# A change to a kernel

A Trainium2 kernel in raw Bass. Each change is traced through the code before it is run; then its result is given, and at the end why.

## The inputs

From the reference program:

~~~python
D_MODEL = 1024
BATCH = 1
SEQ = 256
DEPTH = 2
N_MIXERS = 2
N_NSA_LAYERS = (DEPTH + 1) // 2
N_HG_LAYERS = DEPTH // 2
EPS = 1e-6
ROPE_THETA = 10000.0
NSA_HEADS = 16
NSA_KV_GROUPS = 4
NSA_HPG = NSA_HEADS // NSA_KV_GROUPS
NSA_HEAD_DIM = D_MODEL // NSA_HEADS
NSA_Q_W = NSA_HEADS * NSA_HEAD_DIM
NSA_KV_W = NSA_KV_GROUPS * NSA_HEAD_DIM
NSA_IN = 2 * NSA_Q_W + 6 * NSA_KV_W + 3 * NSA_HEADS
CMP_BLOCK = 32
CMP_STRIDE = 16
CMP_HIDDEN = 4 * NSA_HEAD_DIM
SEL_BLOCK = 64
SEL_TOPK = 16
WINDOW = 512
NSA_QBLOCK = 128
HG_EXPAND = 128
HG_HEADS = D_MODEL // HG_EXPAND
HG_KDIM = HG_EXPAND
HG_VDIM = D_MODEL // HG_HEADS
HG_K_W = HG_HEADS * HG_KDIM
HG_V_W = HG_HEADS * HG_VDIM
HG_IN = 2 * HG_K_W + 2 * HG_V_W
HG_CHUNK = 64
kernel_name = "nsa_hgrn2_interleaved_hybrid"
_drawn_inputs = setup_inputs
def setup_inputs(seed: int = 0) -> dict:
    key = jax.random.key(seed)
    ks = jax.random.split(key, 16)
    nrm = lambda k, shape: jax.random.normal(k, shape, jnp.float32)
    w = lambda k, shape, fan_in: nrm(k, shape) * fan_in ** -0.5
    hd = NSA_HEAD_DIM
    return {
        "x": nrm(ks[0], (BATCH, SEQ, D_MODEL)),
        "norm_w": 1.0 + 0.01 * nrm(ks[1], (DEPTH, D_MODEL)),
        "nsa_w_in": w(ks[2], (N_NSA_LAYERS, D_MODEL, NSA_IN), D_MODEL),
        "nsa_pe_k": 0.02 * nrm(ks[3], (N_NSA_LAYERS, CMP_BLOCK, hd)),
        "nsa_pe_v": 0.02 * nrm(ks[4], (N_NSA_LAYERS, CMP_BLOCK, hd)),
        "nsa_wk1": w(ks[5], (N_NSA_LAYERS, CMP_BLOCK * hd, CMP_HIDDEN), CMP_BLOCK * hd),
        "nsa_wk2": w(ks[6], (N_NSA_LAYERS, CMP_HIDDEN, hd), CMP_HIDDEN),
        "nsa_wv1": w(ks[7], (N_NSA_LAYERS, CMP_BLOCK * hd, CMP_HIDDEN), CMP_BLOCK * hd),
        "nsa_wv2": w(ks[8], (N_NSA_LAYERS, CMP_HIDDEN, hd), CMP_HIDDEN),
        "nsa_w_out": w(ks[9], (N_NSA_LAYERS, NSA_Q_W, D_MODEL), NSA_Q_W),
        "hg_w_in": w(ks[10], (N_HG_LAYERS, D_MODEL, HG_IN), D_MODEL),
        "hg_lb_logits": 0.5 * nrm(ks[11], (DEPTH, HG_K_W)),
        "hg_norm": 1.0 + 0.01 * nrm(ks[12], (N_HG_LAYERS, HG_V_W)),
        "hg_w_out": w(ks[13], (N_HG_LAYERS, HG_V_W, D_MODEL), HG_V_W),
        "final_norm": 1.0 + 0.01 * nrm(ks[14], (D_MODEL,)),
    }
def setup_inputs(seed=0):
    import zlib
    import numpy as np
    out = dict(_drawn_inputs(seed))
    spreads = {}
    factors = {'norm_w': 6.819,
     'nsa_pe_k': 8.0,
     'nsa_pe_v': 32.893,
     'hg_norm': 60.462,
     'final_norm': 33.144}
    for name, (base, spread) in spreads.items():
        noise = np.random.default_rng([zlib.crc32(name.encode()), seed]).standard_normal(out[name].shape)
        drawn = base * np.exp(spread * noise) if base else spread * noise
        out[name] = __import__('jax').numpy.asarray(drawn.astype(out[name].dtype))
    for name, factor in factors.items():
        out[name] = (out[name] * factor).astype(out[name].dtype)
    return out
~~~

## The kernel

This version passes the check below. Parts that the changes do not touch are left out, as marked.

~~~python
from contextlib import ExitStack
import numpy as np
import concourse.bass as bass
from concourse import mybir
P = 128
D = 1024
S = 256
KT = D // P
TT = S // P
UW = 512
H, G, R, HD = 16, 4, 4, 64
CB, CS, NC, NP_ = 32, 16, 15, 32
CH = 256
HH = 8
EPS = 1e-6
NEG = -1e30
NQ = 4
IDLE = (5, 1)
LEVELS = [1, 2, 4, 8, 16, 32, 64]
F32 = mybir.dt.float32
FR = mybir.dt.float32r
BF16 = mybir.dt.bfloat16
U8 = mybir.dt.uint8
ALU = mybir.AluOpType
ACT = mybir.ActivationFunctionType
AX = mybir.AxisListType
NSA_Q, NSA_KC, NSA_KS, NSA_KW, NSA_GL, NSA_Z = 0, 1024, 1536, 2048, 2560, 2608
UNITS = [("nsa", NSA_KS), ("nsa", NSA_KC), ("nsa", NSA_KW), ("nsa", NSA_Q), ("nsa", NSA_Q + UW),
         ("nsa", NSA_Z), ("nsa", NSA_Z + UW), ("nsa_out", 0), ("nsa_out", UW),
         ("hg", 2048), ("hg", 2560), ("hg", 1024), ("hg", 0), ("hg", 1536), ("hg", 512),
         ("hg", 3072), ("hg", 3584), ("hg_out", 0), ("hg_out", UW)]
U_KS, U_KC, U_KW, U_Q0, U_Q1, U_Z0, U_Z1, U_O0, U_O1 = range(9)
V_V0, V_V1, V_F0, V_Q0, V_F1, V_Q1, V_Z0, V_Z1, V_O0, V_O1 = range(9, 19)
NRAW = 2
NS = 4
S_BANKS = (4, 5, 6, 3)
PT_BANKS = (7, 1)
ITEMS = [(0, gp, 2 * gp + g2, rp, None) for gp in range(2) for rp in range(2) for g2 in range(2)]
ITEMS += [(1, gp, 2 * gp + g2, rp, b) for gp in range(2) for rp in range(2) for b in range(2)
          for g2 in range(2)]
NI = len(ITEMS)
NPAIR = NI // 2
JOBS = [(i, gp) for i in range(2) for gp in range(2)]
PAIR_JOB = [JOBS.index(ITEMS[2 * m][:2]) for m in range(NPAIR)]
JOB_LAST = [max(m for m in range(NPAIR) if PAIR_JOB[m] == j) for j in range(4)]
Z_GROUPS = [("pb", u, m2) for u in (U_Z0, U_Z1) for m2 in range(2)]
Z_BANKS = (2, 3, 2, 0)
Z_LAG = 2
Z_ORDER = [(V_Z0, 0), (V_Z1, 0), (V_Z0, 1), (V_Z1, 1)]
STEPS_L = ["diag"] + LEVELS
BEFORE = (3, 2, 2, 3, 3, 2, 1)
AMONG = (6, 7, 8, 9, 10, 11)
ACT_TURNS = (6, 8, 9, 10, 12, 14, 16, 17, 18, 19, 20, 21)
def schedule():
    out = []
    def add(*step, banks=()):
        out.append((step, tuple(banks)))
    def pa(u, t, bank, slices=range(4)):
        for sl in slices:
            add("pa", u, t, sl, banks=(bank,))
    def pb(u, m2, bank, slices=range(4)):
        for sl in slices:
            add("pb", u, m2, sl, banks=(bank,))
    def stage(j):
        for half in range(2):
            add("stage", j, half, banks=(4 + half,))
# ... lines 67 to 103 left out
    fill += [(("pa", u, 0, sl), 2) for u in (U_O0, U_O1) for sl in range(4)]
    def filler(n):
        for _ in range(n):
            if fill:
                step, bank = fill.pop(0)
                add(*step, banks=(bank,))
    add("cmp2", 1, banks=(6,))
    stage(6)
    filler(BEFORE[0])
    add("sc", 0, banks=(7,))
    filler(BEFORE[1])
    stage(7)
    add("scT", 0, banks=(7,))
    filler(BEFORE[2])
    add("sc", 1, banks=(7,))
    filler(BEFORE[3])
    add("scT", 1, banks=(7,))
    filler(BEFORE[4])
    add("pcT", 0, banks=(7,))
    add("s", 0, banks=(S_BANKS[0],))
    filler(BEFORE[5])
    add("pcT", 1, banks=(1,))
    for n in range(1, NS):
        add("s", n, banks=(S_BANKS[n],))
    filler(BEFORE[6])
    for m in range(NPAIR):
        pair = (2 * m, 2 * m + 1)
        for n in pair:
            add("pt", n, banks=(PT_BANKS[n % 2],))
        for n in pair:
            if n + NS < NI:
                add("s", n + NS, banks=(S_BANKS[n % NS],))
        filler(AMONG.count(m))
        for c2 in range(2):
            if m:
                add("pv", m - 1, c2, banks=(0,))
    for c2 in range(2):
        add("pv", NPAIR - 1, c2, banks=(0,))
    filler(len(fill))
    pa(U_O0, 1, 4)
    pa(U_O1, 1, 5, range(0, 2))
    add("hT", 1, 0, 0, banks=(0,))
# ... lines 146 to 176 left out
    for step, bank in zs:
# ... lines 178 to 190 left out
def bank_key(step):
    if step[0] in ("pa", "pb"):
        return step[:3]
    if step[0] == "pv":
        return ("pv", PAIR_JOB[step[1]])
    return step
SCHEDULE = schedule()
# ... lines 198 to 200 left out
    for n, (step, banks) in enumerate(SCHEDULE):
# ... lines 202 to 211 left out
USES, LAST = bank_uses()
UNIT_FIRST, UNIT_LAST = {}, {}
# ... lines 214 to 217 left out
def split_places():
    places, before = ({}, {}), 0
    for u in range(2, len(UNITS)):
        free, used = UNIT_LAST[u - 2], UNIT_FIRST[u]
        for q in range(NQ):
            before = n = max(before, min(used - 1, free + SPREAD[u][q]))
            assert n < used
            places[0].setdefault(n, []).append((u, q))
            places[1].setdefault(min(used - 1, n + LAG.get(u, 2)), []).append((u, q))
    return places
FIRST_ORDER = (("w", 0), ("h", 0), ("h", 1), ("w", 1), ("h", 2), ("h", 3), ("w", 2), ("w", 3), ("h", 4), ("h", 5), ("w", 4),
               ("h", 6), ("h", 7), ("w", 5), ("w", 6), ("w", 7))
def split_count(u, kk):
    return kk + 1 if u == 0 else KT + NQ * (u - 1) + kk // 2 + 1
SPREAD = {U_KW: (3, 3, 4, 5), U_Q0: (9, 10, 11, 12), U_Q1: (5, 6, 7, 8), U_Z0: (6, 8, 10, 12),
          U_Z1: (3, 4, 9, 11), U_O0: (12, 18, 32, 39), U_O1: (32, 38, 46, 54), V_V0: (0, 0, 0, 2),
          V_V1: (0, 0, 1, 1), V_F0: (0, 0, 0, 0), V_Q0: (0, 0, 1, 3), V_F1: (0, 4, 4, 5),
          V_Q1: (1, 2, 2, 4), V_Z0: (0, 0, 2, 3), V_Z1: (3, 4, 11, 23), V_O0: (0, 3, 5, 8),
          V_O1: (4, 5, 5, 6)}
GATED_LAG = 2
LAG = {U_O0: 4, U_O1: 4}
SPLIT_HI_AT, SPLIT_LO_AT = split_places()
def program(nc, t_in, out):
    with ExitStack() as ctx:
        def sb(name, shape, dt=F32, scope=ctx):
            return scope.enter_context(nc.sbuf_tensor(name, shape, dt))
        raw = sb("raw", [P, NRAW, KT, UW])
# ... lines 245 to 247 left out
        h_hi = sb("h_hi", [P, KT, S], FR)
# ... lines 249 to 251 left out
        ident = sb("ident", [P, P])
# ... lines 253 to 271 left out
        gate = sb("gate", [P, TT, 48])
# ... lines 273 to 279 left out
        v_tok = sb("v_tok", [P, TT, 2, G, HD], F32, nsa)
        kc_pad = sb("kc_pad", [P, 2, G, P], FR, nsa)
        vc_bd = sb("vc_bd", [P, 2, P], F32, nsa)
        zT = sb("zT", [P, KT, S], F32, nsa)
# ... lines 284 to 303 left out
        prob_t = sb("prob_t", [P, 4, 512], F32, att)
        s_c = sb("s_c", [P, TT, 512], F32, att)
        p_ct = s_c
        xn_1 = p_ct[:].rearrange("p i c -> p (i c)")
        cst = sb("cst", [P, 2, 3, 16], F32, att)
        att.close()
        s_ct = prob_t[:, 3]
        nsa.close()
        hg = ExitStack()
        qa = sb("qa", [P, HH, S], F32, hg)
        kb = sb("kb", [P, HH, S], F32, hg)
        fg = sb("fg", [P, HH, S], F32, hg)
        ft = sb("ft", [P, HH, S], F32, hg)
# ... lines 317 to 324 left out
        bank = [ctx.enter_context(nc.psum_tensor(f"bank{b}", [P, 512], F32)) for b in range(8)]
        def sem(name):
            return ctx.enter_context(nc.semaphore(name))
# ... lines 328 to 347 left out
        idents = sem("idents")
# ... lines 349 to 372 left out
        gate_v = sem("gate_v")
        cmp_v = sem("cmp_v")
        cmp_exp = sem("cmp_exp")
        cmp_scaled = sem("cmp_scaled")
# ... lines 377 to 381 left out
        y_hi = sem("y_hi")
# ... lines 383 to 399 left out
        def wait_full(eng, key):
            b, k = USES[key]
            eng.wait_ge(filled[b], k + 1)
        def wait_taken(eng, key):
            b, k = USES[key]
            eng.wait_ge(drained[b], k + 1)
        def taken(key):
            return drained[USES[key][0]]
        def bk(key):
            return bank[USES[key][0]]
        def wait_residual(eng, u, t):
            wait_taken(eng, ("pa", u, t))
            wait_taken(eng, ("pa", u + 1, t))
        def wait_unit_used(eng, u):
            wait_full(eng, bank_key(SCHEDULE[UNIT_LAST[u]][0]))
        def wait_pv(eng, it):
            m = it // 2
            if m == JOB_LAST[PAIR_JOB[m]]:
                wait_full(eng, ("pv", PAIR_JOB[m]))
            else:
                eng.wait_ge(pv_done, m + 1 - sum(j < m for j in JOB_LAST))
        def z_rows(group):
            return zT[:, 2 * group:2 * group + 2].rearrange("p k s -> p (k s)")
        def bc(ap, n, at):
            shape = list(ap.shape)
            return ap.unsqueeze(at).broadcast_to(shape[:at] + [n] + shape[at:])
        def level_totals(s, hh):
            hs = slice(4 * hh, 4 * hh + 4)
            if s == 1:
                return fg[:, hs]
            at = S - 2 * S // s
            return ft[:, hs, at:at + S // s]
        def skipped(lv):
            return LEVELS[lv - 1] if lv and LEVELS[lv - 1] >= 16 else 0
        def totals(s, hh):
            return level_totals(s, hh).rearrange("p h (b u) -> p h b u", u=2)
        def scale_item(pool, it):
            pool.wait_ge(scale_d, it + 1)
            nb = 4 if ITEMS[it][0] == 0 else 2
            v = lambda ap: ap.rearrange("p (a b) -> p a b", a=nb)
            pb_ = prob[:, it % (NS + 1)]
            nc.gpsimd.tensor_tensor(v(pb_), v(pb_), bc(scl[:, it, 0:nb], 512 // nb, 2),
                                    ALU.mult).then_inc(scaled, 1)
        def split_parts(u, q):
            if u not in (U_Z0, U_Z1):
                sl = slice(2 * q, 2 * q + 2)
                return [(w_hi[:, u % 2, sl], raw[:, u % NRAW, sl], w_lo[:, u % 2, sl])]
            tile = lambda w, kk: w[:, u % 2, kk].rearrange("p (r g d) -> p r g d", r=R, d=HD)
            return [(tile(w_hi, kk), raw[:, u % NRAW, kk].rearrange("p (g r d) -> p r g d", r=R, d=HD), tile(w_lo, kk))
                    for kk in (2 * q, 2 * q + 1)]
        CONST_LOADS = [(rope_c[:], t_in["c_rope_c"]), (c_mask[:], t_in["c_mask"]),
                       (c_valid[:], t_in["c_valid"]), (tri, t_in["c_tri"]),
                       (pe_t[:], t_in["pe"]), (lbl[:], t_in["lb"]),
                       (w2[:, 0], t_in["w2k"].rearrange("(c p) d -> p c d", p=P)),
                       (w2[:, 1], t_in["w2v"].rearrange("(c p) d -> p c d", p=P))]
        N_CONST = len(CONST_LOADS)
        STAGE = [(U_KS, 0), (U_KS, 1), (U_KW, 0), (U_KW, 1), (U_Q0, 0), (U_Q0, 1), (U_Q1, 0), (U_Q1, 1)]
        block = ctx.enter_context(nc.Block())
        def load_w1(eng, kv):
            w = t_in["w1" + kv].rearrange("(a j d) h -> a d j h", a=2, d=HD)
            for a in range(2):
                eng.dma_start(w1[a * HD:(a + 1) * HD], w[a]).then_inc(w1_in["kv".index(kv)], 16)
        @block.sync
        def _(sp):
            sp.dma_start(x[:, 0], t_in["x"][0:P, :]).then_inc(x_in[0], 16)
            for u, (kind, col) in enumerate(UNITS):
# ... lines 466 to 477 left out
                if kind == "nsa_out":
                    w = w.rearrange("(gp g2 r d) n -> g2 d gp r n", gp=2, g2=2, r=R)
                    for g2 in range(2):
                        for gp in range(2):
                            sp.dma_start(dst[g2 * HD:(g2 + 1) * HD, gp * R:(gp + 1) * R], w[g2][:, gp]).then_inc(raw_in[u % NRAW], 16)
                    continue
                w = w.rearrange("(k p) n -> p k n", p=P)
# ... lines 485 to 499 left out
        def raw_count(u):
            return 16 * sum(4 if UNITS[m][0] == "nsa_out" else 2 for m in range(u % NRAW, u + 1, NRAW) if m >= NRAW)
        @block.tensor
        def _(pe):
            def mm(o, lhsT, rhs, start, stop):
                return nc.tensor.matmul(o, lhsT, rhs, start=start, stop=stop, skip_group_check=True)
            def parts(u, kk):
                pe.wait_ge(lo_done, split_count(u, kk))
            def act_ready(L, t, u):
                if u in (U_O0, U_O1):
                    pe.wait_ge(y_lo, 2 * t + 2)
                elif u in (V_O0, V_O1):
                    for q in range(2):
                        wait_taken(pe, ("yT", t, q))
                else:
                    for q in range(2 if L else 4):
                        wait_taken(pe, ("hT", L, t, q))
            for n, (step, banks) in enumerate(SCHEDULE):
# ... lines 518 to 629 left out
                elif kind == "sc":
                    i = step[1]
                    wait_taken(pe, ("kcT",))
                    for j in range(4 + i, 8, 2):
                        for half in range(2):
                            wait_taken(pe, ("stage", j, half))
                    for g in range(G):
                        for part in range(2):
                            m = mm(ps[:], kc_pad[:, part, g], q2[:, g * R:(g + 1) * R, i * P:(i + 1) * P],
                                   g == 0 and part == 0, g == G - 1 and part == 1)
                elif kind == "scT":
                    i = step[1]
                    wait_taken(pe, ("sc", i))
                    for r in range(R):
                        m = nc.tensor.transpose(ps[:, r * P:(r + 1) * P], s_ct[:, r * P:(r + 1) * P], ident[:])
                elif kind == "pcT":
                    i = step[1]
                    pe.wait_ge(cmp_scaled, i + 1)
                    for r in range(R):
                        m = nc.tensor.transpose(ps[:, r * P:(r + 1) * P], s_c[:, i, r * P:(r + 1) * P], ident[:])
                elif kind == "s":
                    i, gp, g, rp_, br = ITEMS[step[1]]
                    if step[1] == 0:
                        for half in range(2):
                            wait_taken(pe, ("stage", 7, half))
                        pe.wait_ge(idents, 3)
                    for r2 in range(2):
                        h = g * R + 2 * rp_ + r2
                        for part in range(2):
                            keys = k2[:, part, :, g, 0:P] if i == 0 else k2[:, part, br, g]
                            mm(ps[:, r2 * S:(r2 + 1) * S], q2[:, h, i * P:(i + 1) * P], keys, r2 == 0 and part == 0, False)
                    if i == 0:
# ... lines 662 to 666 left out
                    pe.wait_ge(scaled, it + 1)
                    for c in range(4):
                        m = nc.tensor.transpose(ps[:, c * P:(c + 1) * P], prob[:, it % (NS + 1), c * P:(c + 1) * P], ident[:])
                elif kind == "pv":
                    pair = (2 * step[1], 2 * step[1] + 1)
                    i, gp = ITEMS[pair[0]][:2]
                    if first:
                        wait_taken(pe, ("cmp2", 1))
                        wait_taken(pe, ("pcT", i))
                        mm(ps[:], vc_bd[:, gp], p_ct[:, i], True, False)
                    if step[2] == 0:
                        for it in pair:
                            wait_taken(pe, ("pt", it))
                    c2 = step[2]
                    for it in pair:
                        _, _, g, rp_, br = ITEMS[it]
                        vb, kt = (c2, 0) if i == 0 else (br, c2)
                        o = ps[(g % 2) * HD:(g % 2 + 1) * HD, rp_ * S:(rp_ + 1) * S].rearrange("p (r q) -> p r q", r=2)
                        probs = prob_t[:, it % 4].rearrange("p (r c q) -> p c r q", r=2, c=2)[:, c2]
                        m = mm(o, v_tok[:, kt, vb, g], probs, False, last_of_bank)
                elif kind == "lev":
                    _, lv, hh, c = step
                    if lv == 0:
                        for m2 in range(2):
                            wait_taken(pe, ("pb", (V_Q0, V_Q1)[hh], m2))
                        pe.wait_ge(k_lin, hh + 1)
# ... lines 693 to 731 left out
        HI_KEYS = [step for step, _ in SCHEDULE if step[0] == "yT" or step[:2] == ("hT", 1)]
        def squares(act, norm, t):
            unused = stg[:, 0].rearrange("p c q -> p (c q)") if norm == 0 else xn_1 if (norm, t) == (1, 0) else junk[:]
            nc.scalar.activation(unused, x[:, t], ACT.Square, accum_out=stat[:, norm, 0, t:t + 1]).then_inc(sumsq, 1)
            act.wait_ge(sumsq, TT * norm + t + 1)
            act.wait_ge(eps_set, 1)
            nc.scalar.activation(stat[:, norm, 1, t:t + 1], stat[:, norm, 0, t:t + 1], ACT.Sqrt,
                                 scale=1.0 / D, bias=eps_t[:]).then_inc(root, 1)
        @block.scalar
        def _(act):
            def split_hi(u, quarters=range(NQ)):
                if u >= 2:
                    wait_unit_used(act, u - 2)
                if u >= NRAW:
                    act.wait_ge(raw_in[u % NRAW], raw_count(u))
                for q in quarters:
                    if u == 1:
                        act.wait_ge(second_in[q // 2], 16)
                    for dst, src, _ in split_parts(u, q):
                        m = nc.scalar.activation(dst, src, ACT.Copy)
                    m.then_inc(hi_done, 1)
            def h0_hi_part(t, kk):
                wait_full(act, ("hT", 0, t, kk // 2))
                ps = bk(("hT", 0, t, kk // 2))
                nc.scalar.activation(h_hi[:, kk, t * P:(t + 1) * P], ps[:, kk % 2 * P:(kk % 2 + 1) * P], ACT.Copy,
                                     scale=g_cols[:, kk:kk + 1]).then_inc(h0_hi, 1)
            act.dma_start(ident[:], t_in["ident"]).then_inc(ident_in, 16)
            act.dma_start(g_rows[0:KT], t_in["norm_w"][0].rearrange("(k p) -> k p", p=P)).then_inc(g_cols_in, 16)
            act.wait_ge(eps_set, 1)
            nc.scalar.activation(rsum[:, 0, 0:1], eps_t[:], ACT.Sqrt).then_inc(act_step, 1)
            wait_taken(act, ("gc",))
            for n, (step, _) in enumerate(SCHEDULE):
                kind, key = step[0], bank_key(step)
                if LAST.get(key) == n:
                    ps = bk(key)
                    if step == ("hT", 0, 0, 0):
                        for what, kk in FIRST_ORDER:
                            if what == "h":
                                h0_hi_part(0, kk)
                            else:
                                act.wait_ge(first_in[kk // 2], 16)
                                nc.scalar.activation(w_hi[:, 0, kk], raw[:, 0, kk], ACT.Copy).then_inc(hi_done, 1)
                    elif step == ("hT", 0, 1, 0):
                        for kk in range(KT):
# ... lines 776 to 779 left out
                        split_hi(1)
                        nc.scalar.activation(ident_r[:], ident[:], ACT.Copy).then_inc(idents, 1)
                        nc.scalar.activation(ident_b[:], ident[:], ACT.Copy).then_inc(idents, 1)
                    elif kind == "yT" or (kind == "hT" and step[1] == 1):
                        t, q = (step[2], step[3]) if kind == "hT" else (step[1], step[2])
                        wait_full(act, key)
                        nc.scalar.activation(h_hi[:, 4 * q:4 * q + 4, t * P:(t + 1) * P],
                                             ps[:].rearrange("p (k s) -> p k s", k=4), ACT.Copy).then_inc(taken_hi, 1)
                    elif kind == "pa" and step[1] in (U_KS, U_KW, U_Q0, U_Q1):
                        j = STAGE.index(step[1:3])
                        if j >= 2:
                            wait_full(act, ("stage", j - 2, 1))
                        act.wait_ge(r_sum, j + 1)
                        if step[1] in (U_KS, U_KW):
                            nc.scalar.activation(stg[:, j % 2, 0:4].rearrange("p g (u d) -> p g u d", u=2),
                                                 bc(rp[:, 2, 0:G * HD].rearrange("p (g d) -> p g d", d=HD), 2, 2), ACT.Copy).then_inc(r_hi, 1)
                        else:
                            nc.scalar.activation(stg[:, j % 2, :, 0:HD], rp[:, 2].rearrange("p (h d) -> p h d", d=HD), ACT.Copy).then_inc(r_hi, 1)
                    elif kind == "stage":
                        _, j, half = step
# ... lines 800 to 803 left out
                        else:
                            h0 = 8 * (u - U_Q0) + 4 * half
                            dst = q2[:, h0:h0 + 4, t * P:(t + 1) * P]
                        nc.scalar.activation(dst, ps[:].rearrange("p (k s) -> p k s", k=4), ACT.Copy).then_inc(taken(key), 1)
                    elif kind == "cmp1":
                        if step[1]:
                            wait_full(act, ("cmpT", 0))
                        wait_full(act, key)
                        nc.scalar.activation(hid[:], ps[:, 0:CH], ACT.Copy).then_inc(taken(key), 1)
                        if step[1] == 0:
                            load_w1(act, "v")
# ... lines 815 to 822 left out
                    elif kind == "glT":
                        wait_full(act, key)
                        nc.scalar.activation(gate[:], ps[:, 0:TT * 48].rearrange("p (t c) -> p t c", t=TT), ACT.Copy).then_inc(taken(key), 1)
                    elif kind == "kcT":
                        act.wait_ge(zeros, 3)
# ... lines 828 to 830 left out
                                m = nc.scalar.activation(kc_pad[:, part, g, g * NP_:(g + 1) * NP_],
                                                         ps[:, part * P + g * NP_:part * P + (g + 1) * NP_], ACT.Copy)
                                if part == 1 and g == G - 1:
                                    m.then_inc(taken(key), 1)
                    elif kind == "sc":
                        wait_full(act, key)
                        nc.scalar.activation(s_ct, ps[:], ACT.Copy).then_inc(taken(key), 1)
                        if step[1] == 0:
                            act.wait_ge(lb_v, 1)
                            nc.scalar.activation(lb[:, 1:3], lb[:, 1:3], ACT.Exp).then_inc(lb_e, 1)
                    elif kind == "scT":
                        act.wait_ge(cmp_v, step[1] + 1)
                        nc.scalar.activation(s_c[:, step[1]], s_c[:, step[1]], ACT.Exp).then_inc(cmp_exp, 1)
                    elif kind == "pcT":
                        wait_full(act, key)
                        nc.scalar.activation(p_ct[:, step[1]], ps[:], ACT.Copy).then_inc(taken(key), 1)
                    elif kind == "pt" and step[1] in ACT_TURNS:
                        it = step[1]
                        wait_pv(act, it - 4)
                        wait_full(act, key)
                        nc.scalar.activation(prob_t[:, it % 4], ps[:], ACT.Copy).then_inc(taken(key), 1)
                    elif kind == "s":
                        it = step[1]
                        i = ITEMS[it][0]
                        if it >= NS + 1:
                            wait_full(act, ("pt", it - NS - 1))
                        act.wait_ge(rowmax, it + 1)
                        nb = 4 if i == 0 else 2
# ... lines 859 to 867 left out
                    elif kind == "pa" and step[1] in (V_V0, V_V1):
                        u, t = step[1], step[2]
                        wait_full(act, key)
                        nc.scalar.activation(v_hg[:, t, (u - V_V0) * UW:(u - V_V0 + 1) * UW], ps[:], ACT.Copy).then_inc(taken(key), 1)
                    elif kind == "pb" and step[1] in (V_F0, V_F1, V_Q0, V_Q1):
                        u, m2 = step[1], step[2]
# ... lines 874 to 885 left out
                        wait_full(act, key)
                        sq = fg[:].rearrange("p h s -> p (h s)")[:, o * 512:(o + 1) * 512]
                        nc.scalar.activation(sq, ps[:], ACT.Square).then_inc(o_sq, 1)
                        if hh == 1:
                            act.wait_ge(o_sum, 2 * c + 2)
                            nc.scalar.activation(ostat[:, c, 1], ostat[:, c, 0], ACT.Sqrt, scale=1.0 / P, bias=eps_t[:]).then_inc(o_root, 1)
                    elif kind == "pv":
                        i, gp = JOBS[key[1]]
                        half = (slice(None), slice(4 * gp, 4 * gp + 4), slice(i * P, (i + 1) * P))
                        wait_taken(act, key)
                        nc.scalar.activation(h_hi[half], zT[half], ACT.Copy).then_inc(y_hi, 1)
                    if key == ("pb", U_KC, 1):
                        act.wait_ge(wg_in, 16)
                        nc.scalar.activation(wg_hi[:], wg[:], ACT.Copy).then_inc(wg_hi_d, 1)
                        act.wait_ge(const_in, 16 * N_CONST)
                        nc.scalar.activation(tri_b[:], tri, ACT.Copy).then_inc(idents, 1)
                    if key == ("pb", V_F0, 0):
                        act.wait_ge(levels_in, 16)
                        nc.scalar.activation(l_mask[:].rearrange("p l q -> p (l q)"), l_land, ACT.Copy).then_inc(masks_cast, 1)
                    if key == ("pa", U_O1, 0):
                        wait_residual(act, U_O0, 0)
# ... lines 907 to 920 left out
                        t = step[2]
                        wait_taken(act, key)
                        nc.scalar.activation(junk[:, UW:D], x[:, t, UW:D], ACT.Square, accum_out=st(0)).then_inc(sumsq, 1)
                        act.wait_ge(sumsq, 2 * TT + t + 1)
                        act.wait_ge(act_step, 3 + 2 * t)
                        nc.scalar.activation(st(1), st(0), ACT.Sqrt, scale=1.0 / D, bias=st(4)).then_inc(root, 1)
                for u, q in SPLIT_HI_AT.get(n, []):
                    split_hi(u, [q])
        @block.vector
        def _(dve):
            steps = [0]
            def step_(ins):
                ins.then_inc(vec_step, 1)
                steps[0] += 1
            def settled():
                dve.wait_ge(vec_step, steps[0])
            V = nc.vector
            def split_lo(u, quarters=range(NQ)):
                for q in quarters:
                    dve.wait_ge(hi_done, split_count(u, 2 * q))
                    for hi, src, lo in split_parts(u, q):
                        m = V.tensor_tensor(lo, src, hi.bitcast(F32), ALU.subtract)
                    m.then_inc(lo_done, 1)
            def gated_lo(job):
                i, gp = JOBS[job]
                half = (slice(None), slice(4 * gp, 4 * gp + 4), slice(i * P, (i + 1) * P))
                dve.wait_ge(y_hi, job + 1)
                V.tensor_tensor(h_lo[half], zT[half], h_hi[half].bitcast(F32), ALU.subtract).then_inc(y_lo, 1)
            def norm(nrm, t, dst, g_n, sig):
                dve.wait_ge(root, TT * nrm + t + 1)
                V.reciprocal(stat[:, nrm, 2, t:t + 1], stat[:, nrm, 1, t:t + 1]).then_inc(rstd, 1)
                dve.wait_ge(rstd, TT * nrm + t + 1)
                dve.wait_ge(g_in[g_n], 16)
                V.scalar_tensor_tensor(dst, x[:, t], stat[:, nrm, 2, t:t + 1], g_row[:], ALU.mult, ALU.mult).then_inc(sig, 1)
            def item_scale(it):
                i, gp, g, rp_, br = ITEMS[it]
                nb = 4 if i == 0 else 2
                wait_taken(dve, ("s", it))
                V.reciprocal(rrec[:, it, 0:nb], rsum[:, it, 0:nb]).then_inc(recip_d, 1)
                dve.wait_ge(recip_d, it + 1)
                h0 = g * R + 2 * rp_
                gv = gate[:, i].rearrange("p (h b) -> p h b", b=3)[:, h0:h0 + 2]
                if i == 0:
                    V.tensor_tensor(scl[:, it].rearrange("p (r b) -> p r b", r=2), rrec[:, it].rearrange("p (r b) -> p r b", r=2),
                                    gv[:, :, 1:3], ALU.mult).then_inc(scale_d, 1)
                else:
                    V.tensor_tensor(scl[:, it, 0:2], rrec[:, it, 0:2], gv[:, :, 1 + br], ALU.mult).then_inc(scale_d, 1)
            V.memset(eps_t[:], EPS).then_inc(eps_set, 1)
            V.memset(rp[:, 0, 0:S], 0.0).then_inc(rp_zero, 1)
            V.memset(ones, 1.0).then_inc(ones_set, 1)
            V.memset(flat[HD:P, :, :, :, NC:CS], 0.0).then_inc(flat_zero, 1)
            dve.wait_ge(ident_in, 16)
            V.tensor_tensor(fold[:], ident[:, 0:HD], ident[:, HD:P], ALU.add).then_inc(fold_set, 1)
            wait_full(dve, ("gc",))
            V.tensor_copy(g_cols[:], bk(("gc",))[:, 0:KT]).then_inc(taken(("gc",)), 1)
            wait_taken(dve, ("gc",))
            def h0_lo_part(t, kk):
                hk = ("hT", 0, t, kk // 2)
                dve.wait_ge(h0_hi, KT * t + kk // 2 * 2 + 2)
                part = (slice(None), kk, slice(t * P, (t + 1) * P))
                m = V.scalar_tensor_tensor(h_lo[part], bk(hk)[:, kk % 2 * P:(kk % 2 + 1) * P], g_cols[:, kk:kk + 1],
                                           h_hi[part].bitcast(F32), ALU.mult, ALU.subtract)
                if kk % 2:
                    m.then_inc(taken(hk), 1)
            def rstd_diag(t):
                dve.wait_ge(root, t + 1)
                V.reciprocal(stat[:, 0, 2, t:t + 1], stat[:, 0, 1, t:t + 1]).then_inc(rstd, 1)
                dve.wait_ge(rstd, t + 1)
                dve.wait_ge(ident_in, 16)
                V.tensor_scalar(diag[:, t], ident[:], stat[:, 0, 2, t:t + 1], None, ALU.mult).then_inc(diag_set, 1)
            for n, (step, _) in enumerate(SCHEDULE):
                kind, key = step[0], bank_key(step)
                if LAST.get(key) == n:
# ... lines 994 to 1068 left out
                    elif kind == "pb" and step[1] in (U_Z0, U_Z1):
                        wait_full(dve, key)
                        both = lambda ap: ap.rearrange("p (j s) -> p j s", j=2)
                        V.tensor_tensor(both(z_rows(Z_GROUPS.index(key))), both(ps[:]), bc(rs_row, 2, 1), ALU.mult).then_inc(z_scaled, 1)
                    elif kind == "cmp2" and step[1] == 0:
                        wait_full(dve, key)
                        hf = HD // 2
                        dve.wait_ge(idents, 3)
                        step_(V.tensor_tensor(kcr[:, 0], ps[:, 0:HD], rope_c[:, 0], ALU.mult))
                        step_(V.tensor_tensor(kcr[:, 1, 0:hf], ps[:, hf:HD], rope_c[:, 1, 0:hf], ALU.mult))
# ... lines 1079 to 1085 left out
                        settled()
                        V.tensor_tensor(lo2, bc(kcr[:, 2], 2, 1), hi2.bitcast(F32), ALU.subtract).then_inc(kc_v, 1)
                    elif kind == "cmp2":
                        dve.wait_ge(zeros, 3)
# ... lines 1090 to 1094 left out
                    elif kind == "glT":
                        wait_taken(dve, key)
                        gc = gate[:].rearrange("p t (h b) -> p t h b", b=3)[:, :, :, 0]
                        V.tensor_tensor(gc, gc, bc(c_valid[:], H, 2), ALU.mult).then_inc(gate_v, 1)
                    elif kind == "scT":
                        i = step[1]
                        sc = s_c[:, i].rearrange("p (a n) -> p a n", n=NP_)
                        wait_full(dve, key)
                        V.tensor_tensor(sc, ps[:].rearrange("p (a n) -> p a n", n=NP_), bc(c_mask[:, i], H, 1), ALU.add).then_inc(taken(key), 1)
                        wait_taken(dve, key)
                        step_(V.tensor_reduce(cst[:, i, 0], sc, AX.X, ALU.max, negate=True))
                        settled()
                        V.tensor_tensor(sc, sc, bc(cst[:, i, 0], NP_, 2), ALU.add).then_inc(cmp_v, 1)
                        dve.wait_ge(cmp_exp, i + 1)
                        step_(V.tensor_reduce(cst[:, i, 1], sc, AX.X, ALU.add))
                        settled()
                        step_(V.reciprocal(cst[:, i, 2], cst[:, i, 1]))
                        settled()
                        dve.wait_ge(gate_v, 1)
                        gc = gate[:, i].rearrange("p (g r b) -> p r g b", g=G, b=3)[:, :, :, 0]
                        step_(V.tensor_tensor(cst[:, i, 0].rearrange("p (r g) -> p r g", g=G),
                                              cst[:, i, 2].rearrange("p (r g) -> p r g", g=G), gc, ALU.mult))
                        settled()
                        V.tensor_tensor(sc, sc, bc(cst[:, i, 0], NP_, 2), ALU.mult).then_inc(cmp_scaled, 1)
                    elif kind == "s":
                        it = step[1]
                        nb = 4 if ITEMS[it][0] == 0 else 2
                        wait_full(dve, key)
                        V.tensor_reduce(nmax[:, it, 0:nb], ps[:].rearrange("p (a b) -> p a b", a=nb), AX.X, ALU.max,
                                        negate=True).then_inc(rowmax, 1)
                        if it >= 1:
                            item_scale(it - 1)
                    elif kind == "pt":
# ... lines 1128 to 1130 left out
                        if it not in ACT_TURNS:
                            if it >= 4:
                                wait_pv(dve, it - 4)
                            wait_full(dve, key)
                            V.tensor_copy(prob_t[:, it % 4], ps[:]).then_inc(taken(key), 1)
                    elif kind == "pv":
                        job = key[1]
# ... lines 1138 to 1146 left out
                    elif kind == "pa" and step[1] in (U_O0, U_O1, V_O0, V_O1):
# ... lines 1148 to 1155 left out
                        if u == V_O1:
                            dve.wait_ge(root, TT * 2 + t + 1)
                            V.reciprocal(stat[:, 2, 2, t:t + 1], stat[:, 2, 1, t:t + 1]).then_inc(rstd, 1)
                            dve.wait_ge(rstd, TT * 2 + t + 1)
                            dve.wait_ge(x_g, 2 * t + 2)
# ... lines 1161 to 1171 left out
                    elif kind == "lev":
# ... lines 1173 to 1184 left out
                        if c == 1:
# ... lines 1186 to 1188 left out
                            else:
# ... lines 1190 to 1192 left out
                                else:
                                    dve.wait_ge(qa_up, 2 * (lv - 2) + hh + 1)
                                    dve.wait_ge(ft_up, 7 * hh + lv - 1)
                                V.tensor_tensor(half, half, bc(totals(s, hh)[:, :, :, 0], s, 3), ALU.mult).then_inc(qa_up, 1)
                    elif kind == "cross":
                        hh = step[1]
                        wait_full(dve, key)
                        V.tensor_copy(attx[:, 4 * hh:4 * hh + 4], ps[:].rearrange("p (h t) -> p h t", h=4)).then_inc(taken(key), 1)
                    elif kind == "o":
# ... lines 1202 to 1205 left out
                        dve.wait_ge(o_sq, o + 1)
                        V.tensor_reduce(ostat[:, c, 0, 4 * hh:4 * hh + 4], sq.rearrange("p (h v) -> p h v", h=4), AX.X, ALU.add).then_inc(o_sum, 1)
                        dve.wait_ge(z_g, Z_ORDER.index((V_Z0 + hh, c)) + 1)
                        V.tensor_tensor(ys, ps[:], z_hg[:, c, hh * UW:(hh + 1) * UW], ALU.mult).then_inc(taken(key), 1)
                        if hh == 1:
                            dve.wait_ge(o_root, c + 1)
                            V.reciprocal(ostat[:, c, 2], ostat[:, c, 1]).then_inc(o_rstd, 1)
                            dve.wait_ge(o_rstd, c + 1)
                            for half in range(2):
                                wait_taken(dve, ("o", c, half))
                                y4 = y_hg[:, c, half * UW:(half + 1) * UW].rearrange("p (h v) -> p h v", h=4)
                                V.tensor_tensor(y4, y4, bc(ostat[:, c, 2, 4 * half:4 * half + 4], P, 2), ALU.mult).then_inc(o_norm, 1)
                    if key == ("pa", V_V1, 1):
                        dve.wait_ge(lb_e, 1)
# ... lines 1220 to 1225 left out
                            step_(ins())
                            settled()
                    if key == ("pa", U_O1, 0):
                        norm(1, 0, xn_1, 2, normed)
                    if key == ("pa", U_O1, 1):
                        norm(1, 1, y_hg[:, 1], 2, normed)
                for job in range(3):
                    if n == LAST[("pv", job)] + GATED_LAG:
                        gated_lo(job)
                for group, zk in enumerate(Z_GROUPS):
                    if n == LAST[zk] + Z_LAG:
                        dve.wait_ge(z_tanh, group + 1)
                        V.scalar_tensor_tensor(z_rows(group), bk(zk)[:], 1.0, z_rows(group), ALU.add, ALU.mult).then_inc(taken(zk), 1)
                for u, q in SPLIT_LO_AT.get(n, []):
                    split_lo(u, [q])
        @block.gpsimd
        def _(pool):
            GP = nc.gpsimd
            row = lambda ap: ap.unsqueeze(0).broadcast_to([P, D])
            GP.memset(hidT[:], 0.0).then_inc(zeros, 1)
            GP.memset(kc_pad[:].bitcast(F32), 0.0).then_inc(zeros, 1)
            GP.memset(vc_bd[:], 0.0).then_inc(zeros, 1)
            for n, (step, _) in enumerate(SCHEDULE):
                kind, key = step[0], bank_key(step)
# ... lines 1250 to 1314 left out
def shape_constants():
    f = np.float32
    half = HD // 2
    inv = (f(10000.0) ** (-np.arange(half, dtype=f) / f(half))).astype(f)
    def table(pos, scale):
        ang = pos.astype(f)[:, None] * inv[None, :]
        co, si = np.cos(ang), np.sin(ang)
        return np.concatenate([co, co], 1) * f(scale), np.concatenate([-si, si], 1) * f(scale)
# ... lines 1323 to 1328 left out
    rope_c = np.tile(np.stack(c, 1), (G, 1, 1)).astype(f)
# ... lines 1330 to 1338 left out
def kernel(x, norm_w, nsa_w_in, nsa_pe_k, nsa_pe_v, nsa_wk1, nsa_wk2, nsa_wv1, nsa_wv2, nsa_w_out,
# ... lines 1340 to 1355 left out
    t_in = {k[3:]: nc.dram_tensor(k, v.shape, mybir.dt.from_np(v.dtype), kind="ExternalInput").ap() for k, v in arrays.items()}
    t_in["ident"] = t_in["c_ident"]
    out = nc.dram_tensor("out", (S, D), F32, kind="ExternalOutput").ap()
# ... lines 1359 to 1362 left out
~~~

## The check

Each version is built for the chip and then run in the instruction-level simulator with its race detector on. The run must end, and the outputs must be finite and agree with the reference within bounds. A version can fail by a data race, a semaphore race, a deadlock, NaN or inf, wrong values, a read of memory that it has not written, or a refusal by the build. The simulator fills memory that was never written with NaN and refuses most reads of bytes that still belong to an earlier tile.

## Change 1, to the kernel above

~~~diff
--- before.py
+++ after.py
@@ -33,7 +33,7 @@
 V_V0, V_V1, V_F0, V_Q0, V_F1, V_Q1, V_Z0, V_Z1, V_O0, V_O1 = range(9, 19)
 NRAW = 2
 NS = 4
-S_BANKS = (4, 5, 6, 3)
+S_BANKS = (6, 3, 4, 5)
 PT_BANKS = (7, 1)
 ITEMS = [(0, gp, 2 * gp + g2, rp, None) for gp in range(2) for rp in range(2) for g2 in range(2)]
 ITEMS += [(1, gp, 2 * gp + g2, rp, b) for gp in range(2) for rp in range(2) for b in range(2)
@@ -44,12 +44,12 @@
 PAIR_JOB = [JOBS.index(ITEMS[2 * m][:2]) for m in range(NPAIR)]
 JOB_LAST = [max(m for m in range(NPAIR) if PAIR_JOB[m] == j) for j in range(4)]
 Z_GROUPS = [("pb", u, m2) for u in (U_Z0, U_Z1) for m2 in range(2)]
-Z_BANKS = (2, 3, 2, 0)
+Z_BANKS = (2, 2, 2, 2)
 Z_LAG = 2
 Z_ORDER = [(V_Z0, 0), (V_Z1, 0), (V_Z0, 1), (V_Z1, 1)]
 STEPS_L = ["diag"] + LEVELS
-BEFORE = (3, 2, 2, 3, 3, 2, 1)
-AMONG = (6, 7, 8, 9, 10, 11)
+AMONG = (0, 1, 2, 3, 4, 4, 5, 5, 6, 6, 7, 7, 12, 14, 16, 18, 20, 22)
+COMPRESSED = {0: ((("pcT", 0), 7),), 4: ((("sc", 1), 7),), 5: ((("scT", 1), 1),), 7: ((("pcT", 1), 1),)}
 ACT_TURNS = (6, 8, 9, 10, 12, 14, 16, 17, 18, 19, 20, 21)
 def schedule():
     out = []
@@ -109,34 +109,25 @@
                 add(*step, banks=(bank,))
     add("cmp2", 1, banks=(6,))
     stage(6)
-    filler(BEFORE[0])
+    filler(3)
+    add("s", 0, banks=(S_BANKS[0],))
+    add("s", 1, banks=(S_BANKS[1],))
     add("sc", 0, banks=(7,))
-    filler(BEFORE[1])
     stage(7)
-    add("scT", 0, banks=(7,))
-    filler(BEFORE[2])
-    add("sc", 1, banks=(7,))
-    filler(BEFORE[3])
-    add("scT", 1, banks=(7,))
-    filler(BEFORE[4])
-    add("pcT", 0, banks=(7,))
-    add("s", 0, banks=(S_BANKS[0],))
-    filler(BEFORE[5])
-    add("pcT", 1, banks=(1,))
-    for n in range(1, NS):
-        add("s", n, banks=(S_BANKS[n],))
-    filler(BEFORE[6])
+    filler(1)
+    add("scT", 0, banks=(1,))
+    add("s", 2, banks=(S_BANKS[2],))
+    add("s", 3, banks=(S_BANKS[3],))
     for m in range(NPAIR):
-        pair = (2 * m, 2 * m + 1)
-        for n in pair:
+        for n in (2 * m, 2 * m + 1):
             add("pt", n, banks=(PT_BANKS[n % 2],))
-        for n in pair:
             if n + NS < NI:
                 add("s", n + NS, banks=(S_BANKS[n % NS],))
-        filler(AMONG.count(m))
-        for c2 in range(2):
-            if m:
-                add("pv", m - 1, c2, banks=(0,))
+            if n >= 2:
+                add("pv", m - 1, n % 2, banks=(0,))
+            for step, bank in COMPRESSED.get(n, ()):
+                add(*step, banks=(bank,))
+            filler(AMONG.count(n))
     for c2 in range(2):
         add("pv", NPAIR - 1, c2, banks=(0,))
     filler(len(fill))
@@ -235,6 +226,8 @@
           V_Q1: (1, 2, 2, 4), V_Z0: (0, 0, 2, 3), V_Z1: (3, 4, 11, 23), V_O0: (0, 3, 5, 8),
           V_O1: (4, 5, 5, 6)}
 GATED_LAG = 2
+CMP_LAG = 2
+GATED_AT = [max(LAST[("pv", job)], LAST[Z_GROUPS[-1]] + job) for job in range(4)]
 LAG = {U_O0: 4, U_O1: 4}
 SPLIT_HI_AT, SPLIT_LO_AT = split_places()
 def program(nc, t_in, out):
@@ -307,7 +300,6 @@
         xn_1 = p_ct[:].rearrange("p i c -> p (i c)")
         cst = sb("cst", [P, 2, 3, 16], F32, att)
         att.close()
-        s_ct = prob_t[:, 3]
         nsa.close()
         hg = ExitStack()
         qa = sb("qa", [P, HH, S], F32, hg)
@@ -453,6 +445,7 @@
                        (w2[:, 0], t_in["w2k"].rearrange("(c p) d -> p c d", p=P)),
                        (w2[:, 1], t_in["w2v"].rearrange("(c p) d -> p c d", p=P))]
         N_CONST = len(CONST_LOADS)
+        STAGED = {0: 4, 4: 6, 8: 7}
         STAGE = [(U_KS, 0), (U_KS, 1), (U_KW, 0), (U_KW, 1), (U_Q0, 0), (U_Q0, 1), (U_Q1, 0), (U_Q1, 1)]
         block = ctx.enter_context(nc.Block())
         def load_w1(eng, kv):
@@ -641,7 +634,7 @@
                     i = step[1]
                     wait_taken(pe, ("sc", i))
                     for r in range(R):
-                        m = nc.tensor.transpose(ps[:, r * P:(r + 1) * P], s_ct[:, r * P:(r + 1) * P], ident[:])
+                        m = nc.tensor.transpose(ps[:, r * P:(r + 1) * P], s_c[:, i, r * P:(r + 1) * P], ident[:])
                 elif kind == "pcT":
                     i = step[1]
                     pe.wait_ge(cmp_scaled, i + 1)
@@ -650,9 +643,10 @@
                 elif kind == "s":
                     i, gp, g, rp_, br = ITEMS[step[1]]
                     if step[1] == 0:
+                        pe.wait_ge(idents, 3)
+                    if step[1] in STAGED:
                         for half in range(2):
-                            wait_taken(pe, ("stage", 7, half))
-                        pe.wait_ge(idents, 3)
+                            wait_taken(pe, ("stage", STAGED[step[1]], half))
                     for r2 in range(2):
                         h = g * R + 2 * rp_ + r2
                         for part in range(2):
@@ -670,10 +664,6 @@
                 elif kind == "pv":
                     pair = (2 * step[1], 2 * step[1] + 1)
                     i, gp = ITEMS[pair[0]][:2]
-                    if first:
-                        wait_taken(pe, ("cmp2", 1))
-                        wait_taken(pe, ("pcT", i))
-                        mm(ps[:], vc_bd[:, gp], p_ct[:, i], True, False)
                     if step[2] == 0:
                         for it in pair:
                             wait_taken(pe, ("pt", it))
@@ -683,7 +673,11 @@
                         vb, kt = (c2, 0) if i == 0 else (br, c2)
                         o = ps[(g % 2) * HD:(g % 2 + 1) * HD, rp_ * S:(rp_ + 1) * S].rearrange("p (r q) -> p r q", r=2)
                         probs = prob_t[:, it % 4].rearrange("p (r c q) -> p c r q", r=2, c=2)[:, c2]
-                        m = mm(o, v_tok[:, kt, vb, g], probs, False, last_of_bank)
+                        m = mm(o, v_tok[:, kt, vb, g], probs, first, False)
+                    if last_of_bank:
+                        wait_taken(pe, ("cmp2", 1))
+                        wait_taken(pe, ("pcT", i))
+                        m = mm(ps[:], vc_bd[:, gp], p_ct[:, i], False, True)
                 elif kind == "lev":
                     _, lv, hh, c = step
                     if lv == 0:
@@ -755,6 +749,12 @@
                 ps = bk(("hT", 0, t, kk // 2))
                 nc.scalar.activation(h_hi[:, kk, t * P:(t + 1) * P], ps[:, kk % 2 * P:(kk % 2 + 1) * P], ACT.Copy,
                                      scale=g_cols[:, kk:kk + 1]).then_inc(h0_hi, 1)
+            def gated_hi(job):
+                i, gp = JOBS[job]
+                half = (slice(None), slice(4 * gp, 4 * gp + 4), slice(i * P, (i + 1) * P))
+                wait_taken(act, ("pv", job))
+                wait_full(act, Z_GROUPS[-1])
+                nc.scalar.activation(h_hi[half], zT[half], ACT.Copy).then_inc(y_hi, 1)
             act.dma_start(ident[:], t_in["ident"]).then_inc(ident_in, 16)
             act.dma_start(g_rows[0:KT], t_in["norm_w"][0].rearrange("(k p) -> k p", p=P)).then_inc(g_cols_in, 16)
             act.wait_ge(eps_set, 1)
@@ -834,7 +834,7 @@
                                     m.then_inc(taken(key), 1)
                     elif kind == "sc":
                         wait_full(act, key)
-                        nc.scalar.activation(s_ct, ps[:], ACT.Copy).then_inc(taken(key), 1)
+                        nc.scalar.activation(s_c[:, step[1]], ps[:], ACT.Copy).then_inc(taken(key), 1)
                         if step[1] == 0:
                             act.wait_ge(lb_v, 1)
                             nc.scalar.activation(lb[:, 1:3], lb[:, 1:3], ACT.Exp).then_inc(lb_e, 1)
@@ -889,11 +889,6 @@
                         if hh == 1:
                             act.wait_ge(o_sum, 2 * c + 2)
                             nc.scalar.activation(ostat[:, c, 1], ostat[:, c, 0], ACT.Sqrt, scale=1.0 / P, bias=eps_t[:]).then_inc(o_root, 1)
-                    elif kind == "pv":
-                        i, gp = JOBS[key[1]]
-                        half = (slice(None), slice(4 * gp, 4 * gp + 4), slice(i * P, (i + 1) * P))
-                        wait_taken(act, key)
-                        nc.scalar.activation(h_hi[half], zT[half], ACT.Copy).then_inc(y_hi, 1)
                     if key == ("pb", U_KC, 1):
                         act.wait_ge(wg_in, 16)
                         nc.scalar.activation(wg_hi[:], wg[:], ACT.Copy).then_inc(wg_hi_d, 1)
@@ -924,6 +919,9 @@
                         act.wait_ge(sumsq, 2 * TT + t + 1)
                         act.wait_ge(act_step, 3 + 2 * t)
                         nc.scalar.activation(st(1), st(0), ACT.Sqrt, scale=1.0 / D, bias=st(4)).then_inc(root, 1)
+                for job in range(4):
+                    if n == GATED_AT[job]:
+                        gated_hi(job)
                 for u, q in SPLIT_HI_AT.get(n, []):
                     split_hi(u, [q])
         @block.vector
@@ -965,6 +963,19 @@
                                     gv[:, :, 1:3], ALU.mult).then_inc(scale_d, 1)
                 else:
                     V.tensor_tensor(scl[:, it, 0:2], rrec[:, it, 0:2], gv[:, :, 1 + br], ALU.mult).then_inc(scale_d, 1)
+            def cmp_probs(i):
+                sc = s_c[:, i].rearrange("p (a n) -> p a n", n=NP_)
+                dve.wait_ge(cmp_exp, i + 1)
+                step_(V.tensor_reduce(cst[:, i, 1], sc, AX.X, ALU.add))
+                settled()
+                step_(V.reciprocal(cst[:, i, 2], cst[:, i, 1]))
+                settled()
+                dve.wait_ge(gate_v, 1)
+                gc = gate[:, i].rearrange("p (g r b) -> p r g b", g=G, b=3)[:, :, :, 0]
+                step_(V.tensor_tensor(cst[:, i, 0].rearrange("p (r g) -> p r g", g=G),
+                                      cst[:, i, 2].rearrange("p (r g) -> p r g", g=G), gc, ALU.mult))
+                settled()
+                V.tensor_tensor(sc, sc, bc(cst[:, i, 0], NP_, 2), ALU.mult).then_inc(cmp_scaled, 1)
             V.memset(eps_t[:], EPS).then_inc(eps_set, 1)
             V.memset(rp[:, 0, 0:S], 0.0).then_inc(rp_zero, 1)
             V.memset(ones, 1.0).then_inc(ones_set, 1)
@@ -1105,17 +1116,6 @@
                         step_(V.tensor_reduce(cst[:, i, 0], sc, AX.X, ALU.max, negate=True))
                         settled()
                         V.tensor_tensor(sc, sc, bc(cst[:, i, 0], NP_, 2), ALU.add).then_inc(cmp_v, 1)
-                        dve.wait_ge(cmp_exp, i + 1)
-                        step_(V.tensor_reduce(cst[:, i, 1], sc, AX.X, ALU.add))
-                        settled()
-                        step_(V.reciprocal(cst[:, i, 2], cst[:, i, 1]))
-                        settled()
-                        dve.wait_ge(gate_v, 1)
-                        gc = gate[:, i].rearrange("p (g r b) -> p r g b", g=G, b=3)[:, :, :, 0]
-                        step_(V.tensor_tensor(cst[:, i, 0].rearrange("p (r g) -> p r g", g=G),
-                                              cst[:, i, 2].rearrange("p (r g) -> p r g", g=G), gc, ALU.mult))
-                        settled()
-                        V.tensor_tensor(sc, sc, bc(cst[:, i, 0], NP_, 2), ALU.mult).then_inc(cmp_scaled, 1)
                     elif kind == "s":
                         it = step[1]
                         nb = 4 if ITEMS[it][0] == 0 else 2
@@ -1229,8 +1229,11 @@
                         norm(1, 0, xn_1, 2, normed)
                     if key == ("pa", U_O1, 1):
                         norm(1, 1, y_hg[:, 1], 2, normed)
+                for i in range(TT):
+                    if n == LAST[("scT", i)] + CMP_LAG:
+                        cmp_probs(i)
                 for job in range(3):
-                    if n == LAST[("pv", job)] + GATED_LAG:
+                    if n == GATED_AT[job] + GATED_LAG:
                         gated_lo(job)
                 for group, zk in enumerate(Z_GROUPS):
                     if n == LAST[zk] + Z_LAG:
~~~

### Trace

1. The diff, in order.
- `S_BANKS` becomes (6,3,4,5) and `Z_BANKS` all 2. `BEFORE` goes, `AMONG` has 18 entries per item, and `COMPRESSED` places pcT 0, sc 1, scT 1 and pcT 1.
- `schedule`: s 0 and s 1 precede sc 0, stage 7 follows sc 0, and pv halves follow single items.
- `CMP_LAG` and `GATED_AT` are new, and alias `s_ct` goes. sc lands in `s_c[:, i]`, and scT reads it there.
- `STAGED` splits the s waits over stages 4, 6 and 7.
- The pv start flags move to the first probability matmuls. The `vc_bd` matmul moves to the end.
- ACT gets `gated_hi` after the step body. DVE gets `cmp_probs` two steps after scT.

2. Filler count. BEFORE summed to 16 and AMONG held 6, which makes 22. Now 3 + 1 + 18 = 22. The printed tail of `fill` has eight output slices. The head is left out (schedule); 16 z slices fit the names and old counts. On that reading z group 0 ends before the items, group 1 takes n=0..3, group 2 n=4,5 and group 3 n=6,7. The first output unit takes n=12,14,16,18, the second n=20,22, and two slices remain after the last pv.

3. Banks 7 and 1. Order on 7: sc 0, pt 0, pcT 0, pt 2, pt 4, sc 1, pt 6. Order on 1: scT 0, pt 1, pt 3, pt 5, scT 1, pt 7, pcT 1, pt 9. No use is split by another. Score banks: `S_BANKS[n % NS]` gives item n+4 the bank of item n. Stage 7 uses 4 and 5 before s 2 and s 3. cmp2 1 on bank 6 precedes s 0. `bank_uses` is partly left out, and the acquire wait is not quoted.

4. Do early scores read unstaged q or k? Items 0..3 have heads 0..7 at tokens 0..127, which is stage 4. Items 4..7 have heads 8..15, stage 6. Items 8 and up need stages 5 and 7. Each half of every stage shares bank 4 or 5, and `drained[b]` is cumulative, so waiting for 4 covers keys 0..3 and waiting for 7 covers 5. sc 0 keeps its own waits on 4 and 6, and sc 1 on 5 and 7.

5. `s_c[:, i]` now has four lives. ACT copies sc; PE scT waits `wait_taken(pe, ("sc", i))`. DVE overwrites after `wait_full(dve, key)`, so the transpose has finished reading. ACT Exp waits `cmp_v`, cmp_probs waits `cmp_exp`, and pcT waits `cmp_scaled`. ACT then writes `p_ct[:, i]` after `wait_full`. Every handover has a wait.

6. Does delayed `cmp_probs` block? For i=0, scT 0 + 2 is s 3. DVE has then finished s 3, whose PE matmuls precede pcT 0. For i=1 it lands on the second filler of n=5, and pcT 1 comes at n=7. ACT's Exp sits at the scT step, behind no later PE step. `settled()` still separates each dependent pair, and the `gate_v` wait moves along with the block. `item_scale(0)` now precedes scT; its gate columns come from glT, whose DVE branch does `wait_taken(dve, key)`. The position of glT is in left-out schedule lines, ahead of this region.

7. The pv accumulation. The first step runs two matmuls with start=True, both inside one bank. Item even writes partitions 0..63, item odd 64..127. The Trainium skill's PSUM page says start clears bits over the whole 2 KiB bank times the written quadrants. The two clear disjoint quadrants, so neither erases the other's partial sum, and together they clear all of bank 0. The c2=1 step adds. A later pair with rp=1 finds columns 256..511 clear and overwrites. For i=1 the branch b=1 pair adds on b=0. At the end `mm(ps[:], vc_bd[:, gp], p_ct[:, i], False, True)` adds over all 512 columns, all written by then. The values are the same sum.

8. Does that last matmul deadlock? Job 0 ends at n=5 and needs pcT 0 (n=0); job 2 ends at n=17 and needs pcT 1 (n=7). cmp2 1 is earlier still. `m` is reassigned, so the completion increment goes with the last matmul.

9. prob_t slots. pt 4 overwrites slot 0 after pv 0 (n=2,3). pt 6 on ACT waits for pv 1, the last of job 0, through `wait_full`; that ends at n=5. pt 23 needs pv 9, done at n=21. Each awaited pv precedes its pt in PE order, so no cycle arises. pv(m,0) waits for both pt copies, issued at least one item earlier. The removed alias had held slot 3, and no sc uses it now.

10. z on bank 2 alone. DVE drains each group at LAST + 2. Group 0: s 2, before the n=0 filler. Group 1: s 8, before the n=4 filler. Group 2: s 10. Group 3: s 12, before the output unit at n=12. DVE never needs the next group first. Job 0's product at n=5 needs groups 0 and 1, drained by s 8; job 1's at n=9 needs 2 and 3, drained by s 12. The waits in that pv body are left out; a wait there on group 3 for job 0 would hang, but no printed line says so.

11. Does gating overwrite `h_hi` while z projections still read it? Job 0 finishes at n=5, group 3 at n=7. `GATED_AT[0]` is the end of n=7, and `gated_hi` has `wait_full(act, Z_GROUPS[-1])`. `gated_lo` waits `y_hi >= job + 1`, inheriting that for `h_lo`. Job 1 lands at n=9, and the output slice at n=12 waits `y_lo >= 2`. Job 3's low part is called in left-out lines; y_hi 4 comes at the same step as before.

12. `xn_1` aliases p_ct, and the last pv now reads `p_ct[:, 1]` later. ACT and DVE write xn_1 at the last slice of ("pa", U_O1, 0), in the final filler after that pv. `wait_residual` requires that slice taken, and the TensorE page says matmuls complete in program order. Closed, given step 2's count.

13. Weight splits. With the n=3 filler as 0, the first output unit starts at 39; splits fall at 12, 18, 32, 38. The second starts at 66 with splits at 55, 61, 65, 65. All satisfy `n < used`. Their waits on z units point backward.

14. Lifetimes. prob, `s_c` and `rs_row` may overlay other buffers in left-out declarations. prob and s_c are now written before stage 7, and rs_row is read after pt 0..7. The printed lines show no overlap with stg or rp.

15. Weighing. No printed line yields a certain fault. The riskiest new access is `gated_hi(0)` writing h_hi, closed by `wait_full(act, Z_GROUPS[-1])`; next is the late p_ct read, closed by PE order before the last slice. Residual risk lies in the left-out overlays and pv waits. The forecast is a pass.

Verdict before the run: it passes the check (chance of passing: 77 in 100).

### Result

The version passed the check.

## Why change 1 passed

A near version failed with a data race:

~~~text
RaceCondition: Single-core race (core 0)
WRITE(h_hi) without proper synchronization with prior op READ(h_hi) which is PE instruction #727, but this WRITE is only synchronized with PE instructions through #720.
Prior Instruction I-1254 :  PE Matmult out=[dt.float32@bank2_set+256:[[512, 128], [1, 256]]] in=[dt.float32r@h_hi_set:[[2048, 128], [1, 256]], dt.float32r@w_lo_set+384:[[8192, 128], [1, 128]]] start_tensor_calc=False stop_tensor_calc=False tile_size=(128, 128) tile_position=(0, 0) 
[cut]
~~~

From that version to this one (the hunks that bear on the fault; 2 others are left out):

~~~diff
--- before.py
+++ after.py
@@ -49,5 +49,5 @@
 Z_ORDER = [(V_Z0, 0), (V_Z1, 0), (V_Z0, 1), (V_Z1, 1)]
 STEPS_L = ["diag"] + LEVELS
-AMONG = (0, 0, 1, 1, 2, 2, 3, 3, 4, 4, 5, 6, 7, 8, 9, 10, 12, 14, 16, 18, 20, 22)
+AMONG = (0, 1, 2, 3, 4, 4, 5, 5, 6, 6, 7, 7, 12, 14, 16, 18, 20, 22)
 COMPRESSED = {0: ((("pcT", 0), 7),), 4: ((("sc", 1), 7),), 5: ((("scT", 1), 1),), 7: ((("pcT", 1), 1),)}
 ACT_TURNS = (6, 8, 9, 10, 12, 14, 16, 17, 18, 19, 20, 21)
@@ -227,4 +227,6 @@
           V_O1: (4, 5, 5, 6)}
 GATED_LAG = 2
+CMP_LAG = 2
+GATED_AT = [max(LAST[("pv", job)], LAST[Z_GROUPS[-1]] + job) for job in range(4)]
 LAG = {U_O0: 4, U_O1: 4}
 SPLIT_HI_AT, SPLIT_LO_AT = split_places()
@@ -748,4 +750,10 @@
                 nc.scalar.activation(h_hi[:, kk, t * P:(t + 1) * P], ps[:, kk % 2 * P:(kk % 2 + 1) * P], ACT.Copy,
                                      scale=g_cols[:, kk:kk + 1]).then_inc(h0_hi, 1)
+            def gated_hi(job):
+                i, gp = JOBS[job]
+                half = (slice(None), slice(4 * gp, 4 * gp + 4), slice(i * P, (i + 1) * P))
+                wait_taken(act, ("pv", job))
+                wait_full(act, Z_GROUPS[-1])
+                nc.scalar.activation(h_hi[half], zT[half], ACT.Copy).then_inc(y_hi, 1)
             act.dma_start(ident[:], t_in["ident"]).then_inc(ident_in, 16)
             act.dma_start(g_rows[0:KT], t_in["norm_w"][0].rearrange("(k p) -> k p", p=P)).then_inc(g_cols_in, 16)
@@ -882,9 +890,4 @@
                             act.wait_ge(o_sum, 2 * c + 2)
                             nc.scalar.activation(ostat[:, c, 1], ostat[:, c, 0], ACT.Sqrt, scale=1.0 / P, bias=eps_t[:]).then_inc(o_root, 1)
-                    elif kind == "pv":
-                        i, gp = JOBS[key[1]]
-                        half = (slice(None), slice(4 * gp, 4 * gp + 4), slice(i * P, (i + 1) * P))
-                        wait_taken(act, key)
-                        nc.scalar.activation(h_hi[half], zT[half], ACT.Copy).then_inc(y_hi, 1)
                     if key == ("pb", U_KC, 1):
                         act.wait_ge(wg_in, 16)
@@ -917,4 +920,7 @@
                         act.wait_ge(act_step, 3 + 2 * t)
                         nc.scalar.activation(st(1), st(0), ACT.Sqrt, scale=1.0 / D, bias=st(4)).then_inc(root, 1)
+                for job in range(4):
+                    if n == GATED_AT[job]:
+                        gated_hi(job)
                 for u, q in SPLIT_HI_AT.get(n, []):
                     split_hi(u, [q])
@@ -1222,6 +1230,9 @@
                     if key == ("pa", U_O1, 1):
                         norm(1, 1, y_hg[:, 1], 2, normed)
+                for i in range(TT):
+                    if n == LAST[("scT", i)] + CMP_LAG:
+                        cmp_probs(i)
                 for job in range(3):
-                    if n == LAST[("pv", job)] + GATED_LAG:
+                    if n == GATED_AT[job] + GATED_LAG:
                         gated_lo(job)
                 for group, zk in enumerate(Z_GROUPS):
~~~

The easiest place to break is `h_hi`. z slices now run between items, and the z projections read all of `h_hi` as hidden state, while gating overwrites parts of it with y. Job 0's last pv is at n=5. On the fill order that the trace infers, the last z group takes `6, 6, 7, 7`, so it ends after that pv.

Two lines keep this right: `GATED_AT` puts `gated_hi(0)` at the group's last step, and `wait_full(act, Z_GROUPS[-1])` orders the write behind its matmuls. `gated_lo` follows through `y_hi`.

The near version wrote `h_hi` in ACT's pv branch after `wait_taken(act, key)` alone. On the same inferred fill order its AMONG gave the last group n=4, 4, 5, 6, and the fillers at 5 and 6 come after the pv.

The message fits: the read is a matmul into bank 2 from `w_lo_set+384`, which is even unit parity, hence U_Z1, m2=1. It is PE #727, while the write was synchronized only through #720. That the write is job 0's is likely, since the message does not name it.

The rule, from the message and the code, is that a wait covers only PE work up to the awaited increment. The old kernel placed its 16 z slices before the item loop, so every pv completion covered them.

On a chip. No chip run of this version is shown, and a pass in the simulator leaves that open.

The trace in hindsight. Step 11 decided it: it asked whether gating overwrites `h_hi` under pending z reads and closed it with the line that the near version lacks. The recounts agree: 3 + 1 + 18 = 22 fillers, z group 3 at n=6 and 7, pv of job 0 ending at n=5, output units starting at 39 and 66.

Steps 2 and 10 to 13 rest on the inferred head of `fill`. Step 3 lacks `bank_uses`, step 6 the place of glT, step 10 the waits in DVE's pv body, step 14 the buffer overlays. The pass settles, in the simulator, that none of these hangs or races.

To carry over. When independent readers of a buffer are moved later in the schedule, past the event that released its overwrite, check that the overwrite also waits for the last of those readers, and not only for the producer of its new data.
